# A change to a kernel

A Trainium2 kernel in raw Bass. Each change is traced through the code before it is run; then its result is given, and at the end why.

## The inputs

From the reference program:

~~~python
D_MODEL = 1024
BATCH = 1
SEQ = 1024
DEPTH = 1
GRID_W = 64
CTX_LEN = 256
EPS = 1e-6
HY_WIDTH = D_MODEL // 2
HY_ORDER = 2
SHORT_CONV = 3
FILT_BANDS = 8
FILT_EMB = 1 + 2 * FILT_BANDS
FILT_HIDDEN = 64
DECAY_TARGET = 1e-2
FAST_DECAY_PCT = 0.3
SLOW_DECAY_PCT = 1.5
NA_HEADS = 8
NA_HEAD_DIM = 64
NA_WIDTH = NA_HEADS * NA_HEAD_DIM
NA_WIN_H = 8
NA_WIN_W = 16
NA_COL_BLOCK = 16
NA_COL_BAND = 32
N_EXPERTS = 16
EC_CAPACITY = 2
D_FF_EXPERT = 2816
COL_Q = 3 * HY_WIDTH
COL_K = COL_Q + NA_WIDTH
COL_V = COL_K + NA_WIDTH
COL_G_HY = COL_V + NA_WIDTH
COL_G_NA = COL_G_HY + D_MODEL
P_IN = COL_G_NA + D_MODEL
kernel_name = 'hybrid_hyena_natten_ec_dit_block'
~~~

The reference program's inputs, by name, type and shape:

~~~text
x: float32 [1, 1024, 1024]
c: float32 [1, 1024]
ctx: float32 [1, 256, 1024]
c_ctx: float32 [1024]
w_mod: float32 [1, 1024, 6144]
b_mod: float32 [1, 6144]
norm1_g: float32 [1, 1024]
norm2_g: float32 [1, 1024]
w_in: float32 [1, 1024, 5120]
b_in: float32 [1, 5120]
hy_short_w: float32 [1, 3, 1536]
hy_short_b: float32 [1, 1536]
hy_skip: float32 [1, 2, 512]
filt_w1: float32 [1, 17, 64]
filt_b1: float32 [1, 64]
filt_w2: float32 [1, 64, 64]
filt_b2: float32 [1, 64]
filt_w3: float32 [1, 64, 2048]
filt_freq: float32 [1, 64]
na_rpb: float32 [1, 8, 15, 31]
w_branch_hy: float32 [1, 512, 1024]
w_branch_na: float32 [1, 512, 1024]
w_out: float32 [1, 1024, 1024]
w_router: float32 [1, 1024, 16]
w_gate: float32 [1, 16, 1024, 2816]
w_up: float32 [1, 16, 1024, 2816]
w_down: float32 [1, 16, 2816, 1024]
final_g: float32 [1024]
~~~

## The kernel

This version passes the check below. Parts that the changes do not touch are left out, as marked.

~~~python
import math
from contextlib import ExitStack
import numpy as np
import concourse.bass as bass
from concourse import mybir
F32 = mybir.dt.float32
F32R = mybir.dt.float32r
U32 = mybir.dt.uint32
ALU = mybir.AluOpType
ACT = mybir.ActivationFunctionType
AX_X = mybir.AxisListType.X
P = 128
T = 1024
D = 1024
CTX = 256
W = T + CTX
KD = D // P
TT = T // P
NT = W // P
EPS = 1e-6
HY = 512
HEADS, HD = 8, 64
GRID_W = 64
ROWS = T // GRID_W
WIN_H, WIN_W = 8, 16
E_N, CAP, FF = 16, 128, 2816
# ... lines 27 to 34 left out
MOD_CHUNKS = 6 * D // 512
MOD_EARLY = 2 * D // 512
# ... lines 37 to 41 left out
class Tally:
    def __init__(self, eng, step):
        self.eng, self.sem, self.done, self.turn = eng, step.sem, step.done, 0
# ... lines 45 to 49 left out
    def wait(self, but=0):
        self.eng.wait_ge(self.sem, self.turn + self.done - but)
    def then_wait(self, ins):
        self.inc(ins)
        self.wait()
    def enter(self, i, per):
        self.start, self.per = self.done, per
        self.turn = i * per
    def leave(self, turns):
        assert self.done - self.start == self.per, (self.done - self.start, self.per)
        self.done, self.turn = self.start + turns * self.per, 0
        self.step.done = self.done
# ... lines 62 to 64 left out
class Maker:
    def __init__(self, nc, ctx, phase=""):
        self.nc, self.ctx, self.phase = nc, ctx, phase
    def sb(self, name, shape, dt=F32, side="left"):
        return self.ctx.enter_context(self.nc.sbuf_tensor(self.phase + name, shape, dt, side=side))
    def psum(self, name, shape):
        return self.ctx.enter_context(self.nc.psum_tensor(self.phase + name, shape, F32))
    def sem(self, name):
        return self.ctx.enter_context(self.nc.semaphore(name))
def inverse_root(dve, dt, act_sqrt, var, root, inv, tmp):
    act_sqrt()
    dt.then_wait(dve.reciprocal(inv, root))
    dt.then_wait(dve.tensor_tensor(tmp, var, inv, ALU.mult))
    dt.then_wait(dve.tensor_tensor(tmp, tmp, inv, ALU.mult))
    dt.then_wait(dve.tensor_scalar(tmp, tmp, -0.5, 1.5, ALU.mult, ALU.add))
    dt.then_wait(dve.tensor_tensor(inv, inv, tmp, ALU.mult))
SEG_HY, SEG_Q, SEG_K, SEG_V, SEG_G = (0, 6), (6, 2), (8, 2), (10, 2), (12, 8)
N_UNITS = 12
N_BLOCKS = 2 * D // P
QUARTER = 256
BANKS = 7
LATE = MOD_CHUNKS - MOD_EARLY
PIECES = 4
def norm_and_project(nc, sems, a, keep, values):
    h_hi, h_lo, par, ident, c_silu = keep["h_hi"], keep["h_lo"], keep["par"], keep["ident"], keep["c_silu"]
    NC = MOD_EARLY
    with ExitStack() as ctx:
        m = Maker(nc, ctx, "proj_")
# ... lines 93 to 98 left out
        with ExitStack() as first:
            f = Maker(nc, first, "norm_")
            arg, turns = (f.sb(n, [FC, T]) for n in ("arg", "turns"))
            mod_rows_sb = f.sb("mod_row", [2, NC, 512])
# ... lines 103 to 108 left out
            par_rows = f.sb("par_rows", [N_PAR, P])
            c_col = f.sb("c_col", [P, 2, KD])
            ss, var, root, inv, tmp = (f.sb(n, [P, NT]) for n in ("ss", "var", "root", "inv", "tmp"))
            f.sb("room", [P, 2112])
            w_early = f.sb("w_mod", [P, PIECES, 2, 512])
            x_raw = f.sb("x_raw", [P, NT, D], side="right")
            ps_early = f.psum("ps_mod", [P, 2, 512])
# ... lines 116 to 132 stand in the diff
        x_in = [sems(f"x_in{n}") for n in range(3)]
        mlp_ps, mlp_arg, mlp_sin = (sems(n) for n in ("mlp_ps", "mlp_arg", "mlp_sin"))
        silu_ready, piece_used = sems("silu_ready"), sems("w_mod_piece_used")
        turned_in, stats_done = sems("columns_turned"), sems("stats_done")
        xn_ready, xt_done, full_ready, lo_done = (
            sems(n) for n in ("xn_ready", "xt_done", "full_ready", "h_lo_done"))
        cols_ready, var_ready = sems("cols_ready"), sems("var_ready")
        hi_ready, lo_ready, z_done, evacuated, conv_ready = (
            sems(n) for n in ("w_hi_ready", "w_lo_ready", "z_done", "evacuated", "conv_ready"))
# ... lines 142 to 146 left out
        g_hi_ready, g_lo_ready, g_kept = (sems(n) for n in ("g_hi_ready", "g_lo_ready", "g_kept"))
        b_mod_in, mod_used, mod_out = (sems(n) for n in ("b_late_in", "mod_used", "mod_out"))
# ... lines 149 to 153 left out
        V_AT = first_use[-1]
        BLOCKS_AT = 2
        def blocks(u):
            b = 2 * (u - BLOCKS_AT)
            return range(b, b + 2) if 0 <= b < N_BLOCKS else range(0)
        def chunk(u):
            return u - 1 if 1 <= u <= LATE else None
        def bank(u, c, th):
            return first_use[u] + (2 * th + c if u == 0 else 2 * c + th)
        with nc.Block() as block:
            @block.sync
            def _(sp):
# ... lines 166 to 178 left out
                def load_block(b):
                    if b < N_BLOCKS:
                        if b >= 2:
                            sp.wait_ge(g_lo_ready, b - 1)
                        sp.dma_start(g_raw[:, b % 2], g_src[SEG_G[0] * CH_UNIT + b]).then_inc(g_in[b % 2], 16)
# ... lines 184 to 187 left out
                def load_b_mod(n):
                    if n:
                        sp.wait_ge(mod_out, 16 * n)
                    sp.dma_start(mod_row[:], a["b_mod"].rearrange("(n o c) -> n o c", o=1, c=512)[NC + n]
# ... lines 192 to 194 left out
                sp.dma_start(ident[:], a["ident"]).then_inc(small_in, 16)
# ... lines 196 to 200 left out
                sp.dma_start(x_raw[:, TT:NT, :], ctx_src).then_inc(x_in[2], 16)
# ... lines 202 to 212 left out
                for u in range(SEG_V[0]):
                    load(u + 2)
                    if u == BLOCKS_AT - 1:
# ... lines 216 to 219 left out
                        sp.dma_start(bv_rows[:], bass.AP(a["b_in"].tensor, 5 * 512, [[0, P], [1, 512]])).then_inc(bv_in, 16)
                    n = chunk(u)
                    for c in range(CH_UNIT):
                        for b in blocks(u)[c:c + 1]:
                            load_block(b + 2)
                        if n is not None:
                            for q in (2 * c + 2, 2 * c + 3):
                                if PIECES * n + q < PIECES * LATE:
# ... lines 228 to 236 left out
            def _(pool):
                u_d = a["u_d"].rearrange("(c p) t -> c p t", p=P)
                qk_d = a["qk_d"].rearrange("(c p) t -> c p t", p=P)
                def keep_block(b):
                    pool.wait_ge(g_lo_ready, b + 1)
                    pool.dma_start(a["gw_d"][b], g_parts[:].bitcast(F32)).then_inc(g_kept, 16)
                def keep_mod(n):
                    pool.wait_ge(mod_row_ready, NC + n + 1)
                    pool.dma_start(a["mod_d"][0:1, (NC + n) * 512:(NC + n + 1) * 512], mod_row[:]
                                   ).then_inc(mod_out, 16)
                def keep_unit(u, c):
# ... lines 248 to 250 left out
                    elif u < SEG_V[0]:
                        cols = T if u < SEG_K[0] else W
                        pool.wait_ge(evacuated, first_use[u] + (2 * c + 2 if cols == T else 5))
# ... lines 254 to 264 left out
                pool.wait_ge(g_kept, 16 * N_BLOCKS)
                pool.wait_ge(mod_out, 16 * LATE)
            @block.tensor
            def _(pe):
# ... lines 269 to 272 left out
                def turn(n):
# ... lines 274 to 288 left out
                def bank_free(n):
                    if n >= BANKS:
                        pe.wait_ge(evacuated, n - BANKS + 1)
# ... lines 292 to 331 left out
                pe.transpose(ps_col[:, 0:N_PAR], par_rows[:], ident[0:N_PAR, 0:N_PAR]).then_inc(turned_in, 1)
# ... lines 333 to 354 left out
                pe.wait_ge(xn_ready, NT)
# ... lines 356 to 388 left out
            def _(act):
# ... lines 390 to 394 left out
                def split_block(b):
                    act.wait_ge(g_in[b % 2], 16 * (b // 2) + 16)
                    if b:
                        act.wait_ge(g_kept, 16 * b)
                    act.activation(g_parts[:, 0], g_raw[:, b % 2], ACT.Copy).then_inc(g_hi_ready, 1)
                def evacuate(n, out, bias, scale=1.0):
                    act.wait_ge(z_done, n + 1)
                    act.activation(out, ps[:, n % BANKS, :], ACT.Identity, bias=bias, scale=scale
                                   ).then_inc(evacuated, 1)
# ... lines 404 to 429 left out
                for t in range(NT):
# ... lines 431 to 434 left out
                    act.activation(h_full[:].rearrange("p a b -> p (a b)"), x_raw[:, t, :], ACT.Square,
                                   accum_out=ss[:, t:t + 1]).then_inc(stats_done, 1)
# ... lines 437 to 449 left out
                for u in range(1, SEG_V[0]):
# ... lines 451 to 453 left out
                    for c in range(CH_UNIT):
# ... lines 455 to 464 left out
                        else:
                            act.wait_ge(stored[c], 16 * u)
                            if u < SEG_K[0]:
                                x = ch - CH_UNIT * SEG_Q[0]
                                bias, scale = q_bias[:, x:x + 1], HD ** -0.5
                            else:
                                bias, scale = par[:, C_BIN + ch:C_BIN + ch + 1], 1.0
                            for th in range(2):
                                evacuate(bank(u, c, th), stage[:, c, th * 512:(th + 1) * 512], bias, scale)
                    if u >= SEG_K[0]:
# ... lines 475 to 480 left out
                        ins.then_inc(evacuated, 1)
                split(N_UNITS - 1)
            @block.vector
            def _(dve):
                dt = Tally(dve, keep["dve_step"])
                def sine_argument(layer):
# ... lines 487 to 493 left out
                    dt.then_wait(dve.tensor_scalar(turns[:], arg[:], 1.0 / (2.0 * math.pi), ROUND, ALU.mult, ALU.add))
                    dt.then_wait(dve.tensor_scalar(turns[:], turns[:], -ROUND, None, ALU.add))
                    dt.then_wait(dve.scalar_tensor_tensor(out=arg[:], in0=turns[:], scalar=-TWO_PI_HI, in1=arg[:],
                                                          op0=ALU.mult, op1=ALU.add))
                    dt.then_wait(dve.scalar_tensor_tensor(out=arg[:], in0=turns[:], scalar=-TWO_PI_LO, in1=arg[:],
                                                          op0=ALU.mult, op1=ALU.add))
                    dve.tensor_scalar(arg[:], arg[:], 3.1415925, -3.1415925, ALU.min, ALU.max).then_inc(mlp_arg, 1)
                def early_row(n):
                    dve.wait_ge(piece_used, PIECES * n + PIECES)
                    dve.tensor_tensor(mod_rows_sb[:, n, :], ps_early[0:2, n % 2, :], mod_rows_sb[:, n, :], ALU.add
# ... lines 504 to 507 left out
                def low(n):
                    k, g = fills[n]
                    t0, nt, _ = groups[g]
                    cols = slice(t0 * P, (t0 + nt) * P)
# ... lines 512 to 518 left out
                def split_block(b):
                    dve.wait_ge(g_hi_ready, b + 1)
                    dve.tensor_tensor(g_parts[:, 1], g_raw[:, b % 2], g_parts[:, 0].bitcast(F32), ALU.subtract
                                      ).then_inc(g_lo_ready, 1)
                def fold(n, q):
# ... lines 524 to 526 left out
                    for r in range(2):
                        k = 2 * q + r
                        by = c_silu[:, k, 0:1]
                        if k:
                            dt.wait()
                            ins = dve.scalar_tensor_tensor(out=folded[:, n % 2], in0=w_mod[:, q % 2, r, :], scalar=by,
                                                           in1=folded[:, n % 2], op0=ALU.mult, op1=ALU.add)
# ... lines 534 to 537 left out
                    dve.sem_inc(mod_used, 1)
                def add_b_mod(n):
                    dve.wait_ge(mod_done, n + 1)
                    dve.wait_ge(b_mod_in, 16 * n + 16)
                    dve.tensor_tensor(mod_row[:], ps_mod[0:1, :], mod_row[:], ALU.add).then_inc(mod_row_ready, 1)
                def convolve(u, c):
                    ch = CH_UNIT * u + c
                    def w(j):
                        at = C_SW + 12 * j + ch
                        return par[:, at:at + 1]
                    dve.wait_ge(evacuated, bank(u, c, 1) + 1)
                    if u:
                        dve.wait_ge(stored[c], 16 * u)
                    dt.then_wait(dve.tensor_scalar(conv[:, c], z_pad[:, c, 1:T + 1], w(1),
                                                   par[:, C_SB + ch:C_SB + ch + 1], ALU.mult, ALU.add))
                    dt.then_wait(dve.scalar_tensor_tensor(out=conv[:, c], in0=z_pad[:, c, 0:T], scalar=w(0),
                                                          in1=conv[:, c], op0=ALU.mult, op1=ALU.add))
                    dve.scalar_tensor_tensor(out=conv[:, c], in0=z_pad[:, c, 2:T + 2], scalar=w(2),
                                             in1=conv[:, c], op0=ALU.mult, op1=ALU.add).then_inc(conv_ready, 1)
# ... lines 557 to 559 left out
                for layer in range(2):
                    dt.then_wait(dve.tensor_tensor(mlp_col[:, 3 + layer:4 + layer], mlp_col[:, 0:1],
                                                   mlp_col[:, 1 + layer:2 + layer], ALU.mult))
                sine_argument(0)
                dve.wait_ge(stats_done, NT)
                dve.tensor_scalar(var[:], ss[:], 1.0 / D, EPS, ALU.mult, ALU.add).then_inc(var_ready, 1)
                inverse_root(dve, dt, lambda: dve.wait_ge(stats_done, NT + 1), var[:], root[:], inv[:], tmp[:])
# ... lines 567 to 571 left out
                for t in range(4, NT):
# ... lines 573 to 575 left out
                dve.tensor_scalar(q_bias[:], par[:, C_BIN + 12:C_BIN + 16], HD ** -0.5, None, ALU.mult
# ... lines 577 to 584 left out
                for j in range(2):
                    ins = dve.scalar_tensor_tensor(out=scale_col[:, j, :], in0=col[:, 1, j, :], scalar=1.0,
                                                   in1=par[:, C_NORM1:C_BIN], op0=ALU.add, op1=ALU.mult)
# ... lines 588 to 598 left out
                for u in range(1, SEG_V[0]):
# ... lines 600 to 606 left out
                                low(x)
                        if u < SEG_Q[0]:
                            convolve(u, c)
                        if n is not None:
                            fold(n, 2 * c)
                            fold(n, 2 * c + 1)
                    if chunk(u - 1) is not None:
# ... lines 614 to 623 stand in the diff
    return rs[0], rs[1] + WIN_H - rs[0]
T_ROWS = 14
T_MIN = -6
HALF = P // 2
CTX0 = 5 * P
def attend(nc, sems, a, keep, v_tok):
    ident = keep["ident"]
    with ExitStack() as ctx:
        m = Maker(nc, ctx, "attn_")
        q_raw = m.sb("q_raw", [P, 2, T])
        k_raw = m.sb("k_raw", [P, 2, W])
        q_two = m.sb("q_two", [P, 2, T], F32R)
        k_hi, k_lo = m.sb("k_hi", [P, 2, W], F32R), m.sb("k_lo", [P, 2, W], F32R)
        t_raw = m.sb("t_raw", [P, 2, T_ROWS, GRID_W])
        table = m.sb("table", [P, 2, T_ROWS, GRID_W])
        edged = m.sb("edged", [P, 2, WIN_H + 1, GRID_W])
        mask = m.sb("mask", [P, GRID_W])
        score = m.sb("score", [P, 2, (WIN_H + 1) * GRID_W])
# ... lines 642 to 649 stand in the diff
        ps_o = m.psum("ps_o", [P, 2, 512])
        qk_in, t_in = ([sems(f"{n}{s}") for s in range(2)] for n in ("qk_in", "t_in"))
        mask_in = sems("mask_in")
        q_high, k_high, q_split, k_split, tables, scored, max_ready, exps, turned = (
            sems(n) for n in ("q_high", "k_high", "q_split", "k_split", "tables", "scored", "max_ready", "exps", "turned"))
# ... lines 655 to 665 stand in the diff
            if n % 2:
                out.append((4, r0 // 2 + 4))
            return out
        with nc.Block() as block:
            @block.sync
            def _(sp):
                qk = a["qk_d"].rearrange("(w g p) t -> w g p t", w=2, p=HD)
                sp.dma_start(mask[:], a["na_mask"]).then_inc(mask_in, 16)
                rpb = a["rpb"]
                for g in range(HEADS):
                    hh = g % 2
# ... lines 677 to 679 left out
                    for half in range(2):
                        rows = slice(half * HALF, (half + 1) * HALF)
                        sp.dma_start(q_raw[rows, hh], qk[0, g][:, 0:T]).then_inc(qk_in[hh], 16)
                        sp.dma_start(k_raw[rows, hh], qk[1, g]).then_inc(qk_in[hh], 16)
                    if g >= 2:
                        sp.wait_ge(tables, g - 1)
                    for half in range(2):
                        src = bass.AP(rpb.tensor, (g * 15 + 1 - half) * P + 1, [[1, GRID_W], [P, T_ROWS], [1, GRID_W]])
                        sp.dma_start(t_raw[half * HALF:(half + 1) * HALF, hh], src).then_inc(t_in[hh], 16)
# ... lines 689 to 700 stand in the diff
            def _(pe):
                pe.sem_inc(scored, 1)
                pe.sem_inc(turned, 2)
                pe.sem_inc(filled, 2)
                def turn_probs(j, n):
                    pe.wait_ge(exps, UNITS * j + n + 3)
                    pe.wait_ge(copied, UNITS * j + n + 1)
                    for b, _ in blocks(n % TT) + [(5, 0), (6, 0)]:
                        mm = pe.transpose(ps_t[:, b // 4, (b % 4) * P:(b % 4 + 1) * P],
                                          prob[:, n % 2, b * P:(b + 1) * P], ident[:])
                    mm.then_inc(turned, 1)
                def scores(j, s):
                    i, hh = s % TT, s // TT
                    r0, rows = key_rows(i)
                    if i == 0:
                        pe.wait_ge(k_split, 4 * j + 2 * hh + 2)
                        pe.wait_ge(q_split, 2 * j + hh + 1)
                    cols = [(0, r0 * GRID_W, 512), (512, T, CTX)]
                    if rows > WIN_H:
                        cols = [(0, r0 * GRID_W, 512), (512, r0 * GRID_W + 512, GRID_W), (576, T, CTX)]
                    pe.wait_ge(exps, UNITS * j + s + 1)
                    for o, c, w in cols:
                        for x, k in enumerate((k_hi, k_lo)):
# ... lines 724 to 746 stand in the diff
                    elif s < 2 and before:
# ... lines 748 to 769 stand in the diff
                act.sem_inc(exps, 2)
                act.sem_inc(copied, 1)
                act.wait_ge(zeros, 1)
                def high(hh, which):
                    if which:
                        cols = slice((which - 1) * W // 2, which * W // 2)
                        act.activation(k_hi[:, hh, cols], k_raw[:, hh, cols], ACT.Copy).then_inc(k_high, 1)
                    else:
                        act.activation(q_two[:, hh], q_raw[:, hh], ACT.Copy).then_inc(q_high, 1)
                act.wait_ge(qk_in[0], 64)
                high(0, 0)
                high(0, 1)
                high(0, 2)
# ... lines 783 to 792 stand in the diff
                        "p (b q) -> p b q", q=P), ACT.Copy).then_inc(copied, 1)
                def exponentials(j, s):
                    n, w = s, key_rows(s % TT)[1] * GRID_W
# ... lines 796 to 812 stand in the diff
                    elif s < 2 and before:
# ... lines 814 to 824 stand in the diff
            def _(dve):
                dt = Tally(dve, keep["dve_step"])
                dve.sem_inc(used, 2)
                dve.memset(prob[:, :, 9 * GRID_W:CTX0], 0.0).then_inc(zeros, 1)
                dve.memset(keep["w3"][FC:P, :], 0.0)
                dve.memset(keep["h2"][FC:P, :], 0.0)
                dve.memset(edged[0:HALF, :, WIN_H], NEG)
                dve.memset(edged[HALF:P, :, 0], NEG)
                dve.wait_ge(mask_in, 16)
                def low_q(turn, hh):
                    dve.wait_ge(q_high, 2 * turn + hh + 1)
                    dve.tensor_tensor(q_two[HALF:P, hh], q_raw[HALF:P, hh], q_two[HALF:P, hh].bitcast(F32),
                                      ALU.subtract).then_inc(q_split, 1)
                def low_k(turn, hh, half):
                    cols = slice(half * W // 2, (half + 1) * W // 2)
                    dve.wait_ge(k_high, 4 * turn + 2 * hh + half + 1)
                    dve.tensor_tensor(k_lo[:, hh, cols], k_raw[:, hh, cols], k_hi[:, hh, cols].bitcast(F32),
                                      ALU.subtract).then_inc(k_split, 1)
                def make_table(turn, hh):
                    dve.wait_ge(t_in[hh], 32 * turn + 32)
                    dt.then_wait(dve.tensor_tensor(table[:, hh], t_raw[:, hh, :, ::-1], mask[:].unsqueeze(1).broadcast_to(
                        [P, T_ROWS, GRID_W]), ALU.add))
                    for part, first in ((slice(0, HALF), 0), (slice(HALF, P), 1)):
                        src = table[part, hh, first - WIN_H // 2 - T_MIN:first + WIN_H // 2 - T_MIN]
                        dt.inc(dve.tensor_scalar(edged[part, hh, first:first + WIN_H], src, 1.0, None, ALU.mult))
                    dt.wait()
                    dve.sem_inc(tables, 1)
# ... lines 852 to 855 left out
                def maxima(j, s):
                    n, i, hh = s, s % TT, s // TT
                    r0, rows = key_rows(i)
                    w = rows * GRID_W
                    first = r0 - 2 * i - T_MIN
                    bias = edged[:, hh] if rows > WIN_H else table[:, hh, first:first + WIN_H]
                    dve.wait_ge(scored, UNITS * j + n + 2)
                    dt.inc(dve.reduce_max(top[:, n % 2, 1:2], ps_s[:, n % 2, w:w + CTX], AX_X))
                    dt.then_wait(dve.tensor_tensor_reduce(score[:, n % 2, 0:w], ps_s[:, n % 2, 0:w],
                                                         bias.rearrange("p r c -> p (r c)"), 1.0, -3.0e38,
# ... lines 866 to 889 stand in the diff
                            elif s % TT == 5:
# ... lines 891 to 913 stand in the diff
HALF_C = HY // 2
PASSES = 4
def hyena(nc, sems, a, keep, y_t):
    par, ident = keep["par"], keep["ident"]
    with ExitStack() as ctx:
        m = Maker(nc, ctx, "hyena_")
        h2, w3, dft, idft, consts_in = (keep[n] for n in ("h2", "w3", "dft", "idft", "hyena_in"))
# ... lines 921 to 929 left out
        g_parts = m.sb("g_parts", [P, 2, 2, KD, P], F32R)
# ... lines 931 to 939 left out
        g_kept = [sems(f"g_out_kept{s}") for s in range(2)]
# ... lines 941 to 945 left out
        for q in range(PASSES):
            for i in range(NB):
                a_order += [("seg", q, i, pl) for pl in range(4)]
                if i % 2 == 0:
                    a_order += [("turn", q, i), ("turn", q, i + 1)]
# ... lines 951 to 953 left out
        N_G = N_BLOCKS * T // QUARTER
        WINDOW, INPUT, OUTPUT = range(3)
        first = {n: 1 for n in range(NB * (PASSES - 1))}
        second = {n: 1 for n in range(-NB, NB * (PASSES - 1))} | {NB * (PASSES - 1) + i: 6 for i in range(NB)}
        third = {n: 1 for n in range(NB * (PASSES - 1))}
        spread = [(n, k) for n in range(-NB, NB * PASSES) for k, share in enumerate((first, second, third))
# ... lines 960 to 964 left out
        with nc.Block() as block:
            @block.sync
            def _(sp):
# ... lines 968 to 984 left out
                def keep_g(n):
                    sp.wait_ge(g_evacuated, n + 1)
                    sp.dma_start(g_d[n // N_BLOCKS, n % N_BLOCKS], g_out[:, n % 2]).then_inc(g_kept[n % 2], 16)
# ... lines 988 to 997 left out
                for s in range(2):
                    sp.wait_ge(g_kept[s], 16 * N_G // 2)
            @block.gpsimd
            def _(pool):
                for n in range(N_G):
                    if n >= 2:
                        pool.wait_ge(g_done, n - 1)
                    pool.dma_start(g_parts[:, n % 2], a["gw_d"][n % N_BLOCKS]).then_inc(g_in[n % 2], 16)
                    if n % N_BLOCKS == 0:
                        if n:
                            pool.wait_ge(g_done, n)
                        pool.dma_start(h_parts[:], a["hq_d"][n // N_BLOCKS]).then_inc(h_in, 16)
            @block.tensor
            def _(pe):
# ... lines 1012 to 1017 left out
                def taps(q, i):
                    o, h = split(q)
                    for s in range(2):
# ... lines 1021 to 1023 left out
                        for d in range(2):
                            at = (2 * d + o) * HY + h * HALF_C
# ... lines 1026 to 1029 left out
                def gates(n):
                    pe.wait_ge(g_in[n % 2], 16 * (n // 2) + 16)
                    if n % N_BLOCKS == 0:
                        pe.wait_ge(h_in, 16 * (n // N_BLOCKS) + 16)
# ... lines 1034 to 1041 left out
                for p in range(-1, PASSES):
                    q = p + 1
                    for i in range(NB):
# ... lines 1045 to 1071 left out
                        if q < PASSES:
                            pe.wait_ge(a_used, a_at["turn", q, i // 2 * 2 + 1] + 1)
# ... lines 1074 to 1093 left out
            def _(act):
# ... lines 1095 to 1108 left out
                def gates(n):
                    b = C_BIN + SEG_G[0] * CH_UNIT + n % N_BLOCKS
                    act.wait_ge(g_done, n + 1)
                    if n >= 2:
                        act.wait_ge(g_kept[n % 2], 16 * (n // 2))
                    act.activation(g_out[:, n % 2], ps_g[:, n % 2, 0:QUARTER], ACT.Sigmoid, bias=par[:, b:b + 1]
                                   ).then_inc(g_evacuated, 1)
                for p in range(-1, PASSES):
                    for i in range(NB):
                        at = [n for n, what in enumerate(a_order) if what[1] == p + 1
# ... lines 1119 to 1133 left out
            def _(dve):
                dt = Tally(dve, keep["dve_step"])
                def decayed(q, i):
                    dve.wait_ge(decay_in[i % 2], 16 * (NB // 2 * q + i // 2 + 1))
                    if NB * q + i >= 2:
                        before = NB * q + i - 2
                        dve.wait_ge(a_done, a_at["seg", before // NB, before % NB, 3] + 1)
                    for s in range(2):
                        dve.wait_ge(tap_done, 2 * (NB * q + i) + s + 1)
                        ins = dve.tensor_tensor(
                            seg[:, i % 2, s], ps_tap[:, s, :].rearrange("p (d c) -> p d c", d=2),
                            decay[:, i % 2, s, :].unsqueeze(1).broadcast_to([P, 2, HALF_C]), ALU.mult)
                        if i == 0 and s == 0:
                            dt.then_wait(ins)
                            ins = dve.memset(seg[0:1, 0, 0, 1, :], 0.0)
                        ins.then_inc(tap_used, 1)
                def products(p, i):
# ... lines 1151 to 1175 left out
                    dve.sem_inc(y_ready, 1)
# ... lines 1177 to 1212 left out
def merge(nc, sems, a, keep, y_t, m_t):
    with ExitStack() as ctx:
        m = Maker(nc, ctx, "merge_")
        in_hi, in_lo = m.sb("in_hi", [P, 2, 4, T], F32R), m.sb("in_lo", [P, 2, 4, T], F32R)
        na_t = m.sb("na_t", [P, 4, T])
# ... lines 1218 to 1221 left out
        ps = m.psum("ps", [P, 4, 2, 512])
# ... lines 1223 to 1227 left out
        with nc.Block() as block:
            @block.sync
            def _(sp):
# ... lines 1231 to 1234 left out
                for k in range(4):
                    sp.dma_start(na_t[:, k], a["na_d"][k]).then_inc(na_in, 16)
# ... lines 1237 to 1246 left out
            def _(pe):
                pe.sem_inc(branched, 4)
# ... lines 1249 to 1281 left out
            def _(dve):
                dt = Tally(dve, keep["dve_step"])
                dve.sem_inc(bl_ready, 2)
                dve.sem_inc(merged, 4)
# ... lines 1286 to 1316 left out
def project_out(nc, sems, a, keep, m_t, logits):
    ident = keep["ident"]
    with ExitStack() as ctx:
# ... lines 1320 to 1331 left out
        ps_o = m.psum("ps_o", [P, 2, D])
# ... lines 1333 to 1341 left out
        with nc.Block() as block:
            @block.sync
            def _(sp):
# ... lines 1345 to 1348 left out
                for dst, at in ((g1_row, 2 * D), (shift_row, 3 * D), (scale_row, 4 * D)):
                    sp.dma_start(dst[:], bass.AP(mod.tensor, at, [[0, P], [1, D]])).then_inc(rows_in, 16)
                sp.dma_start(gain_row[:], bass.AP(a["norm2_g"].tensor, 0, [[0, P], [1, D]])).then_inc(rows_in, 16)
                sp.dma_start(router[:], a["w_router"].rearrange("(k p) e -> p k e", p=P)).then_inc(rows_in, 16)
                x_t, acc_t, h2_t_d = (a[n].rearrange("(t p) d -> t p d", p=P) for n in ("x", "acc_d", "h2_d"))
                sp.sem_inc(stored[0], 32)
                sp.sem_inc(stored[1], 32)
# ... lines 1356 to 1374 left out
            def _(pe):
                pe.sem_inc(projected, 2)
                pe.sem_inc(turned, 2)
                pe.sem_inc(routed, 2)
# ... lines 1379 to 1390 left out
                def turn(t, s):
# ... lines 1392 to 1416 left out
            def _(act):
                act.sem_inc(copied, 1)
                act.sem_inc(x1_ready, 2)
# ... lines 1420 to 1435 left out
            def _(dve):
                dt = Tally(dve, keep["dve_step"])
                dve.sem_inc(m_split, 2)
                dve.sem_inc(normed, 2)
                def split(t, s):
                    src = m_t[:, :, bass.ds(t * P, P)] if not isinstance(t, int) else m_t[:, :, t * P:(t + 1) * P]
                    dve.wait_ge(projected, t + 1)
                    dt.then_wait(dve.tensor_scalar(m_hi[:, s], src, 1.0, None, ALU.mult))
                    dve.tensor_tensor(m_lo[:, s], src, m_hi[:, s].bitcast(F32), ALU.subtract).then_inc(m_split, 1)
                def residual(t, s, i):
                    dve.wait_ge(projected, t + 3)
                    dve.wait_ge(stored[s], 32 * i + 32)
                    dt.then_wait(dve.tensor_tensor(x1[:, s], ps_o[:, s], g1_row[:], ALU.mult))
                    dve.wait_ge(xt_in[s], 16 * i + 16)
                    dve.tensor_tensor(x1[:, s], x1[:, s], x_in[:, s], ALU.add).then_inc(x1_ready, 1)
                    dve.wait_ge(squared, t + 1)
                    st = [stat[:, s, x:x + 1] for x in range(5)]
                    dve.tensor_scalar(st[1], st[0], 1.0 / D, EPS, ALU.mult, ALU.add).then_inc(var_ready, 1)
                    inverse_root(dve, dt, lambda: dve.wait_ge(rooted, t + 1), st[1], st[2], st[3], st[4])
                    dve.wait_ge(turned, t + 1)
                    dt.then_wait(dve.scalar_tensor_tensor(out=h2[:, s], in0=x1[:, s], scalar=st[3], in1=scale_row[:],
# ... lines 1457 to 1476 left out
CHUNKS = [(c, min(512, FF - c)) for c in range(0, FF, 512)]
UNITS = []
# ... lines 1479 to 1490 left out
def units_laid_out(w_gate, w_up, w_down):
# ... lines 1492 to 1495 left out
    for u, (name, c, q, parts) in enumerate(UNITS):
        at, w = CHUNKS[c]
# ... lines 1498 to 1508 left out
def choose(nc, sems, a, keep, logits, raw, raw_in, gate_col, idx_col):
    ident = keep["ident"]
    with ExitStack() as ctx:
        m = Maker(nc, ctx, "choose_")
        lg = logits[:, 0:TT * E_N].rearrange("p (t e) -> p t e", e=E_N)
        top, total, inv = (m.sb(n, [P, TT]) for n in ("top", "total", "inv"))
# ... lines 1515 to 1522 left out
        ahead, gap = m.sb("ahead", [P, E_N]), m.sb("gap", [P, E_N])
# ... lines 1524 to 1527 left out
        with nc.Block() as block:
# ... lines 1529 to 1547 left out
            def _(dve):
# ... lines 1549 to 1573 left out
                first, second = (lists[:, x, x * E_N:(x + 1) * E_N] for x in (0, 1))
# ... lines 1575 to 1583 left out
def experts(nc, sems, a, keep, raw, raw_in, gate_col, idx_col, out):
    ident = keep["ident"]
    with ExitStack() as ctx:
# ... lines 1587 to 1603 left out
        hi_ready, lo_ready, used, silu_done, multiplied, turned_h, h_high, h_parts = (
# ... lines 1605 to 1646 left out
        with nc.Block() as block:
# ... lines 1648 to 1685 left out
            def _(pe):
                def turn_x(e, half):
# ... lines 1688 to 1691 left out
                    for k in range(4):
                        at = (4 * half + k) * P
# ... lines 1694 to 1702 left out
                def unit(e, u):
# ... lines 1704 to 1720 left out
                    else:
                        ps = (ps_gate if name == "gate" else ps_up)[:, c % 2, 0:w]
# ... lines 1723 to 1801 left out
            def _(dve):
# ... lines 1803 to 1864 left out
                def add(t):
# ... lines 1866 to 1888 left out
def program(nc, a, out):
    with ExitStack() as ctx:
# ... lines 1891 to 1896 left out
        keep = {"ident": m.sb("identity", [P, P]), "par": m.sb("par", [P, N_PAR]),
                "c_silu": m.sb("c_silu", [P, KD, 2]), "dve_step": Steps(sems("dve_step")), "kept": sems("kept")}
        with ExitStack() as mixer:
            with ExitStack() as values:
                with ExitStack() as projection:
# ... lines 1902 to 1906 left out
                    v_tok = norm_and_project(nc, sems, a, keep, values)
# ... lines 1908 to 1930 left out
def laid_out(inputs):
# ... lines 1932 to 1955 left out
    turn = np.arange(BLK)[:, None, None] * (f[None] + 0.5) * (2.0 * math.pi / (2 * BLK))
# ... lines 1957 to 1975 left out
~~~

## The check

Each version is built for the chip and then run in the instruction-level simulator with its race detector on. The run must end, and the outputs must be finite and agree with the reference within bounds. A version can fail by a data race, a semaphore race, a deadlock, NaN or inf, wrong values, a read of memory that it has not written, or a refusal by the build. The simulator fills memory that was never written with NaN and refuses most reads of bytes that still belong to an earlier tile.

## Change 1, to the kernel above

~~~diff
--- before.py
+++ after.py
@@ -116,17 +116,19 @@
             f.psum("ps_room", [P, 2, 512])
             ps_x = f.psum("ps_x", [P, 3, 512])
             ps_col = f.psum("ps_col", [P, 512])
-        v_tok = Maker(nc, values).sb("v_tok", [P, NT, 512], side="right")
+        with ExitStack() as second:
+            f = Maker(nc, second, "proj_")
+            g_raw = f.sb("g_raw", [P, 2, KD, P], side="right")
+            g_parts = f.sb("g_parts", [P, 2, KD, P], F32R, side="right")
+            mod_row = f.sb("mod_row", [1, 512], side="right")
+        v_tok = Maker(nc, values).sb("v_tok", [P, NT, HEADS // 2, 3, HD], side="right")
         w_lo = m.sb("w_lo", [P, 2, KD, UNIT], F32R)
         folded = m.sb("folded", [P, 2, 512])
         stage = m.sb("stage", [P, 2, W])
         w_mod = m.sb("w_mod", [P, 2, 2, 512])
         z_pad = m.sb("z_pad", [P, 2, T + 2])
         conv = m.sb("conv", [P, 2, T])
-        g_raw = m.sb("g_raw", [P, 2, KD, P], side="right")
-        g_parts = m.sb("g_parts", [P, 2, KD, P], F32R, side="right")
         bv_rows = m.sb("bv_rows", [P, 512], side="right")
-        mod_row = m.sb("mod_row", [1, 512], side="right")
         ps = m.psum("ps", [P, BANKS, 512])
         ps_mod = m.psum("ps_mod", [P, 512])
         small_in, SMALL = sems("small_in"), 16 * 14
@@ -614,10 +616,15 @@
                         add_b_mod(chunk(u - 1))
                 split(N_UNITS - 1)
                 dve.wait_ge(bv_in, 16)
+                dve.wait_ge(g_kept, 16 * N_BLOCKS)
+                dve.wait_ge(mod_out, 16 * LATE)
+                dve.memset(v_tok[:, :, :, 1, :], 1.0)
                 for t in range(NT):
                     dve.wait_ge(z_done, V_AT + t + 1)
-                    dve.tensor_tensor(v_tok[:, t, :], ps[:, (V_AT + t) % BANKS, :], bv_rows[:], ALU.add
-                                      ).then_inc(evacuated, 1)
+                    by_pair = "p (j h d) -> p j h d"
+                    dve.tensor_tensor(v_tok[:, t, :, 0:3:2, :],
+                                      ps[:, (V_AT + t) % BANKS, :].rearrange(by_pair, j=HEADS // 2, h=2),
+                                      bv_rows[:].rearrange(by_pair, j=HEADS // 2, h=2), ALU.add).then_inc(evacuated, 1)
     return v_tok
 def key_rows(i):
     rs = [min(max(r - WIN_H // 2, 0), ROWS - WIN_H) for r in (2 * i, 2 * i + 1)]
@@ -642,8 +649,7 @@
         prob = m.sb("prob", [P, 2, CTX0 + CTX])
         prob_t = m.sb("prob_t", [P, 2, 7, P])
         top = m.sb("top", [P, 2, 3])
-        sums = m.sb("sums", [P, 4, 4])
-        na = m.sb("na", [P, TT, P])
+        inverse = m.sb("inverse", [P, P])
         na_t = m.sb("na_t", [P, 4, T])
         ps_s = m.psum("ps_s", [P, 2, 1024])
         ps_t = m.psum("ps_t", [P, 2, 512])
@@ -655,11 +661,6 @@
         copied, filled, used, zeros = (
             sems(n) for n in ("probs_copied", "filled", "used", "zeros"))
         PAIRS, UNITS = HEADS // 2, 2 * TT
-        FILLS = UNITS + TT
-        def f_unit(n):
-            return n + max(n - TT - 2, 0)
-        def f_turn(i):
-            return min(UNITS, i + TT + 3) + i
         def blocks(i):
             r0, n = key_rows(i)
             out = [(b, r0 // 2 + b) for b in range(n // 2)]
@@ -689,12 +690,8 @@
                 for dst, name in ((keep["h2"][0:FC, :], "hidden_d"), (keep["w3"][0:FC, :], "filt_w3"),
                                   (keep["dft"][:], "dft"), (keep["idft"][:], "idft")):
                     sp.dma_start(dst, a[name]).then_inc(keep["hyena_in"], 16)
-                sp.wait_ge(qk_in[0], 64 * PAIRS)
-                sp.wait_ge(t_in[0], 32 * PAIRS)
-                sp.sem_inc(qk_in[0], 64)
-                sp.sem_inc(t_in[0], 32)
                 for j in range(PAIRS):
-                    sp.wait_ge(used, FILLS * (j + 1) + 2)
+                    sp.wait_ge(used, UNITS * (j + 1) + 2)
                     sp.dma_start(a["na_d"][j], na_t[:, j, :]).then_inc(keep["kept"], 16)
                 sp.wait_ge(keep["kept"], KEPT_NA)
             @block.tensor
@@ -724,23 +721,16 @@
                             mm = pe.matmul(ps_s[:, s % 2, o:o + w], q_two[:, hh, i * P:(i + 1) * P],
                                            k[:, hh, c:c + w], start=(x == 0), stop=(x == 1))
                     mm.then_inc(scored, 1)
-                def head_cols(tile, j, hh):
-                    at = j * P + hh * HD
-                    return v_tok[:, tile, at:at + HD] if isinstance(at, int) else v_tok[:, tile, bass.ds(at, HD)]
+                def head_and_ones(tile, j, hh):
+                    return v_tok[:, tile, j, hh:hh + 2, :].rearrange("p x d -> p (x d)")
                 def product(j, n):
                     pe.wait_ge(copied, UNITS * j + n + 2)
-                    f = f_unit(n)
-                    pe.wait_ge(used, FILLS * j + f + 1)
+                    pe.wait_ge(used, UNITS * j + n + 1)
                     todo = blocks(n % TT) + [(5, TT), (6, TT + 1)]
                     for x, (b, tile) in enumerate(todo):
-                        mm = pe.matmul(ps_o[:, f % 2, 0:HD], prob_t[:, n % 2, b, :],
-                                       head_cols(tile, j, n // TT),
+                        mm = pe.matmul(ps_o[:, n % 2, 0:P], head_and_ones(tile, j, n // TT), prob_t[:, n % 2, b, :],
                                        start=(x == 0), stop=(x == len(todo) - 1))
                     mm.then_inc(filled, 1)
-                def turn_out(j, i):
-                    f = f_turn(i)
-                    pe.wait_ge(used, FILLS * j + max(f_unit(TT + i) + 3, f + 1))
-                    pe.transpose(ps_o[:, f % 2, 0:P], na[:, i, :], ident[:]).then_inc(filled, 1)
                 def at_step(j, s, now, before):
                     if s >= 2 and now:
                         turn_probs(j, s - 2)
@@ -748,22 +738,14 @@
                         turn_probs(j - 1, UNITS + s - 2)
                     if now:
                         scores(j, s)
-                    if s == 3 and before:
-                        turn_out(j - 1, TT - 2)
-                        turn_out(j - 1, TT - 1)
                     if s >= 3 and now:
                         product(j, s - 3)
                     elif s < 3 and before:
                         product(j - 1, UNITS + s - 3)
-                        turn_out(j - 1, TT + s - 5)
-                    if s >= TT + 5 and now:
-                        turn_out(j, s - TT - 5)
-                for s in range(UNITS):
-                    at_step(0, s, True, False)
-                with pe.Fori(1, PAIRS) as j:
+                for j in range(PAIRS):
                     for s in range(UNITS):
-                        at_step(j, s, True, True)
-                for s in range(4):
+                        at_step(j, s, True, j > 0)
+                for s in range(3):
                     at_step(PAIRS, s, False, True)
             @block.scalar
             def _(act):
@@ -783,10 +765,8 @@
                 def copy_probs(j, n):
                     lo = 4 if key_rows(n % TT)[1] > WIN_H else 5
                     act.wait_ge(turned, UNITS * j + n + 3)
-                    if n >= 2:
-                        act.wait_ge(filled, FILLS * j + f_unit(n - 2) + 3)
-                    elif not (isinstance(j, int) and j == 0):
-                        act.wait_ge(filled, FILLS * (j - 1) + f_unit(UNITS + n - 2) + 3)
+                    if UNITS * j + n >= 2:
+                        act.wait_ge(filled, UNITS * j + n + 1)
                     act.activation(prob_t[:, n % 2, 0:4, :], ps_t[:, 0, :].rearrange(
                         "p (b q) -> p b q", q=P), ACT.Copy)
                     act.activation(prob_t[:, n % 2, lo:7, :], ps_t[:, 1, (lo - 4) * P:3 * P].rearrange(
@@ -796,17 +776,18 @@
                     act.wait_ge(max_ready, UNITS * j + n + 1)
                     act.wait_ge(turned, UNITS * j + n + 1)
                     act.activation(prob[:, n % 2, 0:w], score[:, n % 2, 0:w], ACT.Exp,
-                                   bias=top[:, n % 2, 2:3], accum_out=sums[:, n % 4, 0:1])
+                                   bias=top[:, n % 2, 2:3])
                     act.activation(prob[:, n % 2, CTX0:CTX0 + CTX], ps_s[:, n % 2, w:w + CTX], ACT.Exp,
-                                   bias=top[:, n % 2, 2:3], accum_out=sums[:, n % 4, 1:2]).then_inc(exps, 1)
+                                   bias=top[:, n % 2, 2:3]).then_inc(exps, 1)
                 def at_step(j, s, now, before):
                     if now:
-                        if s in (1, TT + 1):
-                            nh = s // TT
+                        nh = s // TT
+                        ahead = j + nh < PAIRS
+                        if s in (1, TT + 1) and ahead:
                             act.wait_ge(qk_in[1 - nh], 64 * (j + nh) + 64)
                             act.wait_ge(scored, UNITS * j + TT * nh + 1)
                             high(1 - nh, 0)
-                        if s % TT in (2, 3):
+                        if s % TT in (2, 3) and ahead:
                             high(1 - s // TT, s % TT - 1)
                     if s >= 2 and now:
                         copy_probs(j, s - 2)
@@ -814,11 +795,9 @@
                         copy_probs(j - 1, UNITS + s - 2)
                     if now:
                         exponentials(j, s)
-                for s in range(UNITS):
-                    at_step(0, s, True, False)
-                with act.Fori(1, PAIRS) as j:
+                for j in range(PAIRS):
                     for s in range(UNITS):
-                        at_step(j, s, True, True)
+                        at_step(j, s, True, j > 0)
                 for s in range(2):
                     at_step(PAIRS, s, False, True)
             @block.vector
@@ -866,24 +845,17 @@
                                                          ALU.add, ALU.max, top[:, n % 2, 0:1]))
                     dve.tensor_scalar(top[:, n % 2, 2:3], top[:, n % 2, 0:1], top[:, n % 2, 1:2], -1.0,
                                       ALU.max, ALU.mult).then_inc(max_ready, 1)
-                def keep_out(j, i):
-                    f = f_turn(i)
-                    dve.wait_ge(filled, FILLS * j + f + 3)
-                    dve.tensor_scalar(na_t[:, j, i * P:(i + 1) * P], ps_o[:, f % 2, 0:P], 1.0, None,
+                def normalize(j, n):
+                    i, hh = n % TT, n // TT
+                    head, total = (slice(x * HD, (x + 1) * HD) for x in (hh, 1 - hh))
+                    dve.wait_ge(filled, UNITS * j + n + 3)
+                    dt.then_wait(dve.reciprocal(inverse[head], ps_o[total, n % 2, 0:P]))
+                    dve.tensor_tensor(na_t[head, j, i * P:(i + 1) * P], ps_o[head, n % 2, 0:P], inverse[head],
                                       ALU.mult).then_inc(used, 1)
-                def normalize(j, n):
-                    i = n % TT
-                    f = f_unit(n)
-                    dt.then_wait(dve.tensor_tensor(sums[:, n % 4, 2:3], sums[:, n % 4, 0:1],
-                                                   sums[:, n % 4, 1:2], ALU.add))
-                    dt.then_wait(dve.reciprocal(sums[:, n % 4, 3:4], sums[:, n % 4, 2:3]))
-                    dve.wait_ge(filled, FILLS * j + f + 3)
-                    dve.tensor_scalar(na[:, i, n // TT * HD:(n // TT + 1) * HD], ps_o[:, f % 2, 0:HD],
-                                      sums[:, n % 4, 3:4], None, ALU.mult).then_inc(used, 1)
                 def at_step(j, s, now, before):
                     if now:
                         maxima(j, s)
-                        if 2 <= s % TT <= 5:
+                        if 2 <= s % TT <= 5 and j + s // TT < PAIRS:
                             at = (j + s // TT, 1 - s // TT)
                             if s % TT == 2:
                                 low_q(*at)
@@ -891,23 +863,14 @@
                                 make_table(*at)
                             else:
                                 low_k(*at, s % TT - 3)
-                    if s <= 3 and before:
-                        for i in [TT + s - 6] + [TT - 2, TT - 1] * (s == 3):
-                            keep_out(j - 1, i)
-                    if s >= TT + 6 and now:
-                        keep_out(j, s - TT - 6)
                     if s >= 3 and now:
                         normalize(j, s - 3)
                     elif s < 3 and before:
                         normalize(j - 1, UNITS + s - 3)
-                for s in range(UNITS):
-                    at_step(0, s, True, False)
-                with dve.Fori(0, PAIRS - 1) as turn:
-                    dt.enter(turn, 6 + 4 * UNITS)
+                for j in range(PAIRS):
                     for s in range(UNITS):
-                        at_step(turn + 1, s, True, True)
-                    dt.leave(PAIRS - 1)
-                for s in range(4):
+                        at_step(j, s, True, j > 0)
+                for s in range(3):
                     at_step(PAIRS, s, False, True)
 BLK = 256
 NB = T // BLK
~~~

### Trace

1. Hunks in order.
 - Allocation: `g_raw`, `g_parts`, `mod_row` go into a closed right-side stack. `v_tok` becomes [P,10,4,3,64] on the right; `bv_rows` follows.
 - V evacuation: DVE gains waits on `g_kept` and `mod_out`, a memset of slot 1, and a strided add.
 - `attend` buffers: `sums`, `na` removed; `inverse` [P,128] added.
 - `FILLS`, `f_unit`, `f_turn` removed; counts of `used` and `filled` change.
 - SP: dummy increments of `qk_in`, `t_in` removed.
 - PE: operands of `product` swapped, `turn_out` removed, loop unrolled.
 - ACT: `filled` wait, no `accum_out`, `ahead` guard, unrolled.
 - DVE: `normalize` rewritten, `keep_out` removed, guard, unrolled.

2. Right-side bytes per partition. `g_raw` 8192, `g_parts` 8192, `mod_row` 2048, total 18432 from the top. `v_tok` is 10*768*4 = 30720 and covers all of it; `bv_rows` takes 30720..32768, clear of the three. The old right side was 40960, so projection needs less there. In `attend`, growth is 10240 + 512 - 64 - 4096 = 6592. The printed attend tiles sum to 102168, plus 30720 gives 132888; the persistent tiles are partly unseen, so the total cannot be formed, with about 80 KB left for them.

3. Can `v_tok` writes hit live `g_raw` or `g_parts`? The first new write is the memset, after `dve.wait_ge(g_kept, 16 * N_BLOCKS)`, i.e. 256. The last store of `g_parts` waits for `g_lo_ready` 16, which follows `g_hi_ready` 16 and the g_in load. Reader, writer and loader of both tiles are behind that wait. For `mod_row`: LATE = 12 - 4 = 8, wait 128; store 7 waits for `mod_row_ready` of the last `add_b_mod`, which itself waits `b_mod_in` 128. Covered.

4. Can the new waits deadlock? `blocks(u)` runs u=2..9 for b=0..15, and `add_b_mod(chunk(u - 1))` last runs at u=9 with chunk 7. Both precede the V part in DVE order. Pool stores need those results and evacuations up to unit 9, made by ACT. PE may run at most seven V tiles ahead and stalls in `bank_free` without blocking anything the stores need. The printed lines show no cycle; pool's order at 254 to 264 is left out.

5. `g_raw` and `mod_row` now overlay different `x_raw` tiles: `x_raw` is 40960 at the same top, so `g_raw` covers t=8,9, `g_parts` t=6,7, `mod_row` half of t=5. Formerly they sat over t=0..4. Is the first load late enough? Block loads start near u = 1, in the branch `if u == BLOCKS_AT - 1`, after `load(u + 2)`; lines 216 to 219 are left out. PE visibly waits `xn_ready, NT` in its preparation. The first wait is unseen, so this remains a small residual risk.

6. Operand shapes of the V add: out `v_tok[:, t, :, 0:3:2, :]` is [P,4,2,64] with steps 192,128,1; ps and `bv_rows` are rearranged to [P,4,2,64]. That is three free dims, and the Trainium skill's "VectorE" operand page describes three 3-D patterns for this instruction. One PSUM input only. Memset fills slot 1 for all ten tiles and four pairs, steps 768 and 192 merging. Every byte of `v_tok` is written before `attend`, whose block follows this one.

7. `product`: stationary is slots hh, hh+1, 128 contiguous columns; moving is `prob_t` 128 columns. For hh=0 rows 0..63 hold values, 64..127 the sum; for hh=1 the reverse. `head, total` slices give 0/64 accordingly. The output is already channel by query, the layout the removed transpose gave. Both operands are fp32 as before.

8. Does the ones sum equal the old `accum_out`? i=0: 8 rows, blocks 0..3 plus 5,6: 512+256 columns. i=2: r0=0, 9 rows, block 4 also, columns 576..639 zeroed by memset. i=5: r0=6, block 4 uses tile 7. i=7: r0=8, tiles 4..7. Same terms, positive total, so the reciprocal is finite.

9. Counts. `used` starts at 2: product(0,0) waits 1, product(0,2) waits 3 = normalize 0 done, product(3,15) waits 64 = 2+62, normalize 13 of pair 3 done, same bank 1. `filled` starts at 2: normalize(0,0) waits 3, (1,0) waits 19, (3,15) waits 66 = 2+64. `copy_probs` at index 2 waits 3 = product 0 done; at index 63 waits 64, product index 61 done. SP waits 18, 34, 50, 66. All exact.

10. Tail: s=0,1,2 with j=4 gives PE turns 14,15 and products 13,14,15; ACT copies 14,15; DVE normalizes 13,14,15. Nothing is left over. The removed fourth step served only transposes.

11. Guards: ACT at j=3, s=9 has j+nh=4, skipped; s=1 runs with `qk_in[1]` at 256, supplied by four turns of 64. DVE skips the same turns at s=10..13. PE's last needs are `k_split` 4*3+2+2 = 16 and `q_split` 8, both produced. `t_in` reaches 128, the largest wait. The removed SP increments are no longer wanted.

12. `Tally` without `enter`/`leave`: `turn` stays 0 and `done` grows per increment. Lines 45 to 49 are left out; the projection phase visibly uses it unrolled and later phases continue the count.

13. `inverse` reuse: reciprocal writes `inverse[head]`, waited by `dt`, then the multiply reads it. The next reciprocal may follow directly in the tail (12 to 13, 13 to 14), same half. Is that unordered? It is write after read on one engine; the skill's PSUM page calls the VectorE queue strict FIFO, and its VectorE page says the next op does not start until the pipe empties. The stale-read warning there concerns read after write, which the `dt` wait covers. In the main steps `maxima` puts a completion wait between. A stricter detector would be the only objection.

14. Partition shift in reciprocal: PSUM 64..127 in, SBUF 0..63 out, one input. The multiply has inputs and output on the same half, one from PSUM and one from SBUF. PE meanwhile writes only the other `ps_o` bank. Legal by the access rules.

15. Forecast: counts, layout and arithmetic agree. The riskiest new access is the memset of `v_tok` over `g_parts` and `mod_row`, closed by `dve.wait_ge(g_kept, 16 * N_BLOCKS)` and `dve.wait_ge(mod_out, 16 * LATE)`. Residual doubts are the unseen first loads over `x_raw` and the tail reuse of `inverse`, either a data race. A pass is expected.

Verdict before the run: it passes the check (chance of passing: 80 in 100).

### Result

The version failed with a data race.

~~~text
RaceCondition: Single-core race (core 0)
WRITE(attn_inverse) without proper synchronization with prior op READ(attn_inverse) which is DVE instruction #646, but this WRITE is only synchronized with DVE instructions through #645.
Prior Instruction I-5618 : DVE TensorTensor wait:S[dve_step]>=322 out=[dt.float32@attn_na_t_set+265728:[[4096, 64], [1, 128]]] in=[dt.float32@attn_ps_o_set+65536:[[1024, 64], [1, 128]], dt.float32@attn_inverse_set+8192:[[128, 64], [1, 128]]] op=AluOpType.mult  update:S[used]++1
Current Instruction I-5620 : DVE Reciprocal wait:S[filled]>=64 out=[dt.float32@attn_inverse_set+8192:[[128, 64], [1, 128]]] in=[dt.float32@attn_ps_o_set+512:[[1024, 64], [1, 128]]]  update:S[dve_step]++1
~~~

## Trying a fix

Step 13 names this reuse but wrongly lets queue order excuse it. The current `Reciprocal` waits `filled` for 64 = 16*3 + 13 + 3, so it is `normalize(3, 13)`, the first of the tail. It overwrites `inverse` at partition 64 (8192/128), which the prior `TensorTensor`, the multiply of `normalize(3, 12)` and DVE instruction #646, reads. That multiply's own wait for 322 covers only its reciprocal, #645. In the main steps a wait in `maxima` follows each multiply; the tail has none, so 13 to 14 and 14 to 15 slip too. The change's shared `inverse` in `normalize` set it off. A repair that keeps the single `inverse` must await the previous multiply. Its `used` increment serves: 2 + UNITS*j + n counts every earlier one, and a wait inside `normalize` mends all three places without another buffer.

~~~diff
--- before.py
+++ after.py
@@ -849,4 +849,5 @@
                     i, hh = n % TT, n // TT
                     head, total = (slice(x * HD, (x + 1) * HD) for x in (hh, 1 - hh))
+                    dve.wait_ge(used, UNITS * j + n + 2)
                     dve.wait_ge(filled, UNITS * j + n + 3)
                     dt.then_wait(dve.reciprocal(inverse[head], ps_o[total, n % 2, 0:P]))
~~~

The reciprocal of `normalize(3, 13)` now waits `used` for 63, which the multiply of unit 12 raises on completion; 64 and 65 cover the next two. At unit 0 the wait is 2, met by the initial `sem_inc`, so no deadlock arises. Each next increment is ordered after the wait, so no semaphore race follows, and no space is added. The remaining risk is a fault in later phases that the stop at the tail hid. Chance of passing: 88 in 100.

The patched version passed the check.

The run confirms that completion of the previous multiply was the missing order; the patched version was not run on a chip. The patch cures the fault, keeps the single `inverse`, and gives up nothing of the change. Two phrases are too narrow or too wide: "covers only its reciprocal, #645" should read through #645, and "follows each multiply" fails for the last main step, whose multiply comes after `maxima`.

## Why change 1 failed

For this pair, the check's rule is that the write after a read on DVE needs a wait or an explicit drain that covers the reader. Before the change, `sums[:, n % 4, ...]` rotated over four slots, so consecutive calls of the tail shared none.

The Trainium skill's VectorE page disagrees for this pair: PSUM is read at quadrant 2, then at quadrant 0, so under its held model the reciprocal starts only after every earlier Vector instruction finishes. The same holds for 13 to 14 and for 14 to 15, so by that model only the checker objects, and the patch's wait states an order that the chip would already keep.

The trace in hindsight. Step 13 found the exact place, including "12 to 13", and then dismissed it: "A stricter detector would be the only objection". Step 15 listed the tail reuse as a residual doubt beside a forecast of a pass.

Step 13 also quoted the pipe-drain sentence without the page's qualifier that a next op that is not held starts earlier. The held rule was the argument needed for the chip, and it was not worked out.

The printed code showed the gap: the multiply increments `used`, and no printed DVE line of the failing version waits on `used`. The wait on `filled` does not carry it either: `product(3, 13)` waits `used` for 62, which reaches only the multiply of unit 11.

Step 5's doubt about the first loads over `x_raw` is no fault in this check, since the patched version keeps that layout and passed.

To carry over. When a rotating scratch buffer becomes a single one, check at every reuse, the drained tail included, that a wait or an explicit drain before the next write covers the last reader, even with both on VectorE. The wait may be for the reader itself or, as in `maxima`, for a later compute instruction of the same engine. Judge the checker's rule separately from the chip's held rule.
